# Two-layer transformer trunk with stick-breaking attention, gated branches and key-selected experts

A Trainium2 kernel in raw Bass, and a series of changes to it. Each change is traced through the code, then its result is given.

The kernel runs two layers, each with four head pairs of attention and further branches, a gated mix, an output projection and an expert stage. One instruction stream per engine works on fixed SBUF offsets, several of which alias, and on eight PSUM banks; weight tiles arrive in a four-slot ring and are split into a high and a low part for the matmuls. In each head pair the vector engine forms softplus values in `attS`, the pool engine masks their diagonal blocks, and the scalar and vector engines split them into `attSh` and `attSl`. The tensor engine then adds sums over these blocks into the scores in `att`, which the scalar engine exponentiates into `attW`. Every order between engines, and between a vector engine write and that engine's later read of it, comes from counting semaphores or from `link`, which waits for the instruction just issued.

## The inputs

The reference program's inputs, by name, type and shape:

~~~text
x: float32 [1, 512, 1024]
p: float32 [2, 1, 512, 256]
norm_mix: float32 [2, 1024]
w_in: float32 [2, 1024, 6656]
q_norm: float32 [2, 64]
k_norm: float32 [2, 64]
conv_w: float32 [2, 3, 512]
pool_w: float32 [2, 4, 128, 128]
pool_scale: float32 [2, 512]
w_branch: float32 [2, 3, 512, 1024]
w_out: float32 [2, 1024, 1024]
norm_ffn: float32 [2, 1024]
w_query: float32 [2, 1024, 2048]
sub_keys: float32 [2, 8, 2, 128, 128]
expert_u: float32 [2, 16384, 1024]
expert_v: float32 [2, 16384, 1024]
norm_ple: float32 [2, 1024]
w_ple_gate: float32 [2, 1024, 1024]
w_ple_proj: float32 [2, 256, 1024]
~~~

## The kernel

This version passes the check below. Parts that the changes do not touch are left out, as marked.

~~~python
import concourse.bass as bass
from concourse import mybir
from contextlib import ExitStack, contextmanager
P = 128
D, SEQ, DEPTH = 1024, 512, 2
DC = D // P
DH, SCALE_ROOT = 64, 8.0
NBLK = SEQ // P
PAIRS = 4
GROUPS = 4
NB = 3
HP, NK, TOPK = 16, 128, 16
PH = HP // 2
SLOTS = PH * TOPK
EPS = 1e-6
RING, RAW, AHEAD = 8, 4, 4
EG = 4
NG = NK // EG
MT = 3
M = MT * P
N_MIX = 0
N_GATE = N_MIX + 8 * PAIRS
N_BR = N_GATE + NB * DC
N_OUT = N_BR + NB * DC // 2
N_QRY = N_OUT + DC
N_U = N_QRY + HP
N_V = N_U + NK
N_PT = N_V + NK
N_PLE = N_PT + 4
T = N_PLE + DC
assert T % RING == 0 and N_U % RING == 4 and N_V % RING == 4
EARLY = 15
LAST_E = 2 * (EARLY - 1)
X_ODD = N_U + EARLY * EG
X_END = X_ODD + 12 * (EARLY - 1)
assert X_END + 7 * EG == N_PT and NG == 2 * EARLY + 2
TURNS = ((12, 8), (12, 19), (9, 29))
HOT_E, POOL_E, LAST_T = 36, 124, 116
EXP_TAIL = 110
V_MIX = 0
V_BR = V_MIX + 8 * PAIRS
V_OUT = V_BR + NB * DC
V_QRY = V_OUT + DC
V_ADD = V_QRY + HP
V_ALL = V_ADD + DC
X_READ = (NB + 2) * (DC - 1)
A_U = NB * DC
EARLY_PJ = 4
A_PLE = A_U + NK
A_ALL = A_PLE + DC
assert V_ALL % 4 == 0
C_GAIN = 0
C_QG = C_GAIN + DEPTH * 3 * DC
C_KG = C_QG + DEPTH
C_CW = C_KG + DEPTH
C_PS = C_CW + DEPTH * GROUPS * 3
C_WIN = C_PS + DEPTH * GROUPS
C_CNT = C_WIN + GROUPS
C_EPS = C_CNT + GROUPS * 16
C_QEPS = C_EPS + 1
NVEC = C_QEPS + 1
TB = 32
NTB = M // TB
QUADS = M // 4
HOT_END = HOT_E + QUADS * 2 // 3
HOT_PARTS = ((HOT_E, (EARLY * EG - HOT_E) // 8), (EARLY * EG, (HOT_END - EARLY * EG) // 8))
assert TB // 4 == DC and HOT_END < EXP_TAIL < LAST_T and (POOL_E - AHEAD) % 8 == 0
def quads_at(e):
    k = (e - HOT_E) % 8
    first = (e - HOT_E) // 8 * 12 + k // 2 * 3 + k % 2 * 2
    return range(first, first + 2 - k % 2)
DVE_LAYER, DVE_PAIR, DVE_TURN = 213, 14, 2
LOWEST = -3.0e38
class Steps:
    def __init__(self, eng, sem, passed):
        self.eng, self.sem, self.base, self.k, self.passed = eng, sem, 0, 0, passed
    def link(self, ins, apart=False):
        self.k += 1
        ins.then_inc(self.sem, 1)
        self.eng.wait_ge(self.sem, self.base + self.k)
        if apart:
            self.eng.sem_inc(self.passed, 1)
# ... lines 83 to 90 left out
def trunk_kernel(nc, xT, stream, keys, vec, out):
    f32, f32r, u32 = mybir.dt.float32, mybir.dt.float32r, mybir.dt.uint32
    ALU, ACT, AX = mybir.AluOpType, mybir.ActivationFunctionType, mybir.AxisListType
    gate_table = nc.dram_tensor("gate_table", (NTB, P, NK * TB), f32, kind="Internal").ap()
    early = nc.dram_tensor("early", (P, NK, SEQ), f32, kind="Internal").ap()
# ... lines 96 to 98 left out
    def area(size):
        top[0] += size
        return top[0] - size
    def sb(name, off, shape, dt=f32):
        return nc.alloc_sbuf_tensor_at(name, shape, dt, offset=off)
    KB = 1024
# ... lines 105 to 133 left out
    def packed(name, off, dt=f32):
        return [sb(f"{name}{s}", off + 4 * sum(SEQ - z * P for z in range(s)), [P, SEQ - s * P], dt) for s in range(NBLK)]
    attS = [packed(f"attS{h}_", o_r + 5 * KB * h) for h in range(2)]
    attSl = [packed(f"attSl{h}_", o_r + 5 * KB * h, f32r) for h in range(2)]
    attW = [packed(f"attW{h}_", o_r + 5 * KB * h) for h in range(2)]
    attSh = [packed(f"attSh{h}_", o_r + (10 + 5 * h) * KB, f32r) for h in range(2)]
    rest = [sb(f"rest{h}", o_r + 20 * KB + 3 * KB * h, [P, 3 * P]) for h in range(2)]
    restl = [sb(f"restl{h}", o_r + 20 * KB + 3 * KB * h, [P, 3 * P], f32r) for h in range(2)]
    resth = [sb(f"resth{h}", o_r + 43 * KB // 2 + 3 * KB * h, [P, 3 * P], f32r) for h in range(2)]
    vT = sb("vT", o_t + 33 * KB // 2, [P, SEQ])
    qrs = sb("qrs", o_r + 20 * KB, [P, SEQ])
    ksq = sb("ksq", o_r + 22 * KB, [P, SEQ])
    qb = sb("qb", o_r + 24 * KB, [P, SEQ])
    kb = sb("kb", o_r + 26 * KB, [P, SEQ])
    vb = sb("vb", o_r + 28 * KB, [P, NBLK, P])
    ccb = sb("ccb", o_r + 30 * KB, [P, SEQ])
# ... lines 150 to 155 left out
    BR = sb("BR", o_b, [P, NB, GROUPS, SEQ])
# ... lines 157 to 163 left out
    SC = sb("SC", o_t, [P, NBLK, HP, NK])
# ... lines 165 to 182 left out
    LB = sb("LB", o_r + 24 * KB, [P, 2, 4, 2, NK], f32r)
# ... lines 184 to 204 left out
    with ctx:
        banks = ctx.enter_context(nc.psum_tensor("banks", [P, 8, SEQ], f32))
# ... lines 207 to 211 left out
        def sem(name):
            return ctx.enter_context(nc.semaphore(name))
# ... lines 214 to 234 left out
        v_turned, v_ready = sem("v_turned"), sem("v_ready")
        def two(name):
            return [sem(f"{name}{h}") for h in range(2)]
        z_ready, abs_ready, ln_ready, sp_ready = two("z_ready"), two("abs_ready"), two("ln_ready"), two("sp_ready")
        sp_masked, arg_ready, w_ready, w_masked = two("sp_masked"), two("arg_ready"), two("w_ready"), two("w_masked")
        sp_hi, sp_lo, signs_ready = two("sp_hi"), two("sp_lo"), sem("signs_ready")
        rest_begun, rest_ready, rest_hi, rest_lo = two("rest_begun"), two("rest_ready"), two("rest_hi"), two("rest_lo")
        pv_ready, pv_taken = sem("pv_ready"), sem("pv_taken")
        pooled, pooled_hi, pooled_lo = sem("pooled"), sem("pooled_hi"), sem("pooled_lo")
        br_hi, br_lo, mix_ready, mix_hi, mix_lo = sem("br_hi"), sem("br_lo"), sem("mix_ready"), sem("mix_hi"), sem("mix_lo")
        sc_high = sem("sc_high")
        keys_hi, keys_lo, qh_ready, scores_out, sc_ready = sem("keys_hi"), sem("keys_lo"), sem("qh_ready"), sem("scores_out"), sem("sc_ready")
        top_ready, ex_ready, slots_ready, turned, tabs_ready = sem("top_ready"), sem("ex_ready"), sem("slots_ready"), sem("turned"), sem("tabs_ready")
        found_ready = sem("found_ready")
# ... lines 249 to 257 left out
        def score_bank(k):
            return 6 if k == HP - 2 else 4 - k % 2 * 2
        def late_bank(m):
            return bank[(1, 0, 7, 3)[m - EARLY_PJ]]
        def apart(eng):
            eng.sem_inc(passed, 1)
        def number(l, k, i=0):
            return l * T + i * 8 + k, l * (T // RAW) + i * 2 + k // RAW
        def width(k):
            k = k % T
            return P if k < N_GATE and k % 8 == 7 else SEQ if k in (N_PT, N_PT + 1) else 1024
        @block.sync
        def _(sp):
            def load(n, at):
                for r in range(RAW):
                    sp.wait_ge(lo_split, n + (r + 1))
                    sp.dma_start(raw[r][:, :], stream[bass.ds(at + r, 1), :, :].rearrange("a p n -> (a p) n"))\
                      .then_inc(raw_in[r], 16)
# ... lines 276 to 295 left out
        def _(pool):
# ... lines 297 to 308 left out
            pool.affine_select(out=negtri[:, :], in_=negones[:, :], compare_op=ALU.is_ge, fill=0.0,
                               base=0, pattern=[[-1, P]], channel_multiplier=1).then_inc(const_ready, 1)
            def keep_later(buf, sb_, done):
                d = buf[sb_][:, 0:P]
                pool.affine_select(out=d, in_=d, compare_op=ALU.is_gt, fill=0.0,
                                   base=0, pattern=[[1, P]], channel_multiplier=-1).then_inc(done, 1)
            def gather_squares(o):
                pool.wait_ge(sq_ready, o * DC + 2)
                pool.tensor_tensor(sqs[:, :], sq[:, 0, :], sq[:, 1, :], ALU.add).then_inc(sq_used, 2)
                for c in range(2, DC - 1):
                    pool.wait_ge(sq_ready, o * DC + c + 1)
                    pool.wait_ge(sq_used, 2 + o * DC + c)
                    pool.tensor_tensor(sqs[:, :], sqs[:, :], sq[:, c % 2, :], ALU.add).then_inc(sq_used, 1)
            gather_squares(0)
            with pool.Fori(0, DEPTH) as l:
                with pool.Fori(0, PAIRS) as b:
                    a = l * (4 * PAIRS) + b * 4
                    for h in range(2):
                        for i, s in enumerate(reversed(range(NBLK))):
                            pool.wait_ge(sp_ready[h], a + i + 1)
                            apart(pool)
                            if s == 1:
                                pool.affine_select(out=rest[h][:, 0:P], in_=attS[h][s][:, 0:P], compare_op=ALU.is_gt, fill=0.0,
                                                   base=0, pattern=[[1, P]], channel_multiplier=-1).then_inc(rest_begun[h], 1)
                            keep_later(attS[h], s, sp_masked[h])
                    for h in range(2):
                        for i, s in enumerate(reversed(range(NBLK))):
                            pool.wait_ge(w_ready[h], a + i + 1)
                            apart(pool)
                            keep_later(attW[h], s, w_masked[h])
                gather_squares(l * 3 + 1)
                def split(k, i=0):
                    n = l * T + i * 8 + k
                    pool.wait_ge(hi_split, n + 1)
                    pool.tensor_tensor(lo[k % RING][:, :], raw[k % RAW][:, :], hi[k % RING][:, :].bitcast(f32),
                                       ALU.subtract).then_inc(lo_split, 1)
                pool.wait_ge(lo_split, RAW + l * T + N_U + AHEAD)
                apart(pool)
# ... lines 347 to 349 left out
                def cells(q):
                    apart(pool)
                    pool.indirect_dma_start(hval[:, q:q + 1], None, early_cells,
                                            bass.IndirectOffsetOnAxis(tail_h[:, q:q + 1], 0)).then_inc(h_in[q // 4 % 2], 16)
                def rows(j):
                    if j >= 4:
                        pool.wait_ge(axpy_done, l * SLOTS + (j - 2))
                    apart(pool)
                    pool.indirect_dma_start(vrow[j % 4][:, :], None, stream_rows,
                                            bass.IndirectOffsetOnAxis(tail_v[:, j:j + 1], 0)).then_inc(vrow_in[j % 4], 16)
# ... lines 360 to 374 left out
        def _(act):
# ... lines 376 to 382 left out
            def split(l, k, i=0):
                n, turn = number(l, k, i)
                w = width(k)
                act.wait_ge(raw_in[k % RAW], turn * 16 + 16)
                act.wait_ge(tile_done, n + 1)
                act.activation(hi[k % RING][:, 0:w], raw[k % RAW][:, 0:w], ACT.Copy).then_inc(hi_split, 1)
            def square(l, k, c):
                if k == 0:
# ... lines 391 to 397 left out
            def round_h(l, k, c):
                gain = vt[:, bass.ds(l * (3 * DC) + C_GAIN + k * DC + c, 1)]
                act.activation(xh[:, c, :], hT[:, c, :], ACT.Copy, scale=gain).then_inc(xh_ready, 1)
            def root(l, k):
                act.wait_ge(sq_used, 2 + (l * 3 + k) * DC + DC)
                act.activation(rs[k][:, :], bank[6][:, :], ACT.Sqrt, scale=1.0 / D, bias=vt[:, C_EPS:C_EPS + 1])\
                   .then_inc(root_ready, 1)
# ... lines 405 to 416 left out
            act.wait_ge(const_ready, 1)
            act.activation(tri_r[:, :], negtri[:, :], ACT.Copy).then_inc(signs_ready, 1)
            act.activation(ones_r[:, :], negones[:, :], ACT.Copy).then_inc(signs_ready, 1)
            with act.Fori(0, DEPTH) as l:
                root(l, 0)
                act.wait_ge(scale_ready, l + 1)
                act.activation(rs2[:, :], rs[0][:, :], ACT.Square).then_inc(square_ready, 1)
                with act.Fori(0, PAIRS) as b:
# ... lines 425 to 440 left out
                    def decay(h):
                        for i, s in enumerate(in_turn):
                            act.wait_ge(abs_ready[h], a + i + 1)
                            act.activation(attS[h][s][:, :], attS[h][s][:, :], ACT.Exp, scale=-1.0)\
                               .then_inc(exp_ready[h], 1)
                    def logs(h):
                        for i, s in enumerate(reversed(range(NBLK))):
                            act.wait_ge(exp_ready[h], a + (1, 3, 3, 4)[i])
                            act.activation(attS[h][s][:, :], attS[h][s][:, :], ACT.Ln, bias=1.0)\
                               .then_inc(ln_ready[h], 1)
                    def high_sums(h):
                        for i, s in enumerate(reversed(range(NBLK))):
                            act.wait_ge(sp_masked[h], a + i + 1)
                            act.activation(attSh[h][s][:, :], attS[h][s][:, :], ACT.Copy).then_inc(sp_hi[h], 1)
                        act.wait_ge(rest_begun[h], l * PAIRS + b + 1)
                        act.wait_ge(rest_ready[h], l * PAIRS + b + 1)
                        act.activation(resth[h][:, :], rest[h][:, :], ACT.Copy).then_inc(rest_hi[h], 1)
                    def weights(h):
                        act.wait_ge(arg_ready[h], l * PAIRS + b + 1)
                        for s in reversed(range(NBLK)):
                            act.activation(attW[h][s][:, :], att[h][s], ACT.Exp).then_inc(w_ready[h], 1)
                    decay(0)
                    logs(0)
# ... lines 464 to 470 left out
                    weights(1)
                    act.wait_ge(pooled, l * PAIRS + b + 1)
                    act.activation(ph[:, :], pv[:, :], ACT.Copy).then_inc(pooled_hi, 1)
                    split(l, 9, b)
                    split(l, 10, b)
# ... lines 476 to 478 left out
                def squash(j, m):
                    act.wait_ge(gate_scaled, 2 + l * (NB * DC) + j * DC + m + 1)
                    g = G3[:, bass.ds(j, 1), m, :].rearrange("p a t -> p (a t)")
                    act.activation(g, g, ACT.Sigmoid).then_inc(act_evac, 1)
# ... lines 483 to 489 left out
                for c in range(GROUPS):
                    act.wait_ge(x_read, l * X_READ + (NB - 1) * (DC - 1) + c + 1)
                    act.activation(brh[:, 0, c, :], BR[:, 0, c, :], ACT.Copy).then_inc(br_hi, 1)
                squash(NB - 1, DC - 1)
                split(l, N_GATE + DC - 1 + AHEAD, NB - 1)
                for j in range(NB):
# ... lines 496 to 499 left out
                    for c in range(GROUPS if j else 0):
                        act.activation(brh[:, j % 2, c, :], BR[:, j, c, :], ACT.Copy).then_inc(br_hi, 1)
                    if j > 0:
                        for k in range(DC // 2):
                            split(l, N_BR + (j - 1) * (DC // 2) + k + AHEAD)
                for m in range(DC):
                    if m % 2 == 0:
                        split(l, N_BR + DC + m // 2 + AHEAD)
                    act.wait_ge(mix_ready, l * DC + m + 1)
                    act.activation(mh[:, m, :], G3[:, 0, m, :], ACT.Copy).then_inc(mix_hi, 1)
                for m in range(DC):
                    split(l, N_OUT + m + AHEAD)
# ... lines 512 to 517 left out
                act.wait_ge(keys_in, l * 16 + 16)
                act.activation(keyhl[:, :, 0, :], keyraw[:, :, :], ACT.Copy).then_inc(keys_hi, 1)
                def take_scores(l, k):
                    act.wait_ge(scores_out, l * HP + k + 1)
                    for z in range(2):
                        part = bank[score_bank(k) + z][:, :].rearrange("p (c h k) -> p c h k", h=2, k=NK)
                        out = act.activation(SC[:, z * 2:z * 2 + 2, k, :], part[:, :, 0, :], ACT.Copy)
                    out.then_inc(sc_high, 1)
                def round_xn(c):
                    act.wait_ge(xn_ready, l * DC + c + 1)
                    if c < DC - 1:
                        act.wait_ge(x_read, l * X_READ + NB * (DC - 1) + c + 1)
                    act.activation(xh[:, c, :], xn[c][:, :], ACT.Copy).then_inc(xh_ready, 1)
# ... lines 531 to 556 left out
                def even(e):
                    return e // EG * 2 * EG + e % EG
                def odd(e):
                    return even(e - EARLY * EG) + EG
                def exponents(c):
                    act.wait_ge(top_ready, l * NBLK + c + 1)
                    act.activation(ex[:, :, :], ex[:, :, :], ACT.Exp, scale=rsT[:, c:c + 1]).then_inc(ex_ready, 1)
# ... lines 564 to 589 left out
                def fetch(g, r, u):
                    act.dma_start(gb[:, u, :, :],
                                  gate_table[:, :, bass.ds(g * (EG * TB), EG * TB)].rearrange("b p n -> p b n"))\
                       .then_inc(gate_in[u], 16)
                    act.dma_start(eb[:, u, :, :], early[:, bass.ds(g * EG, EG), 0:M]).then_inc(early_in[u], 16)
                def high(g, u):
                    act.wait_ge(a_ready, l * NG + g + 1)
                    act.activation(ah[:, u, :, :], af[:, :, :], ACT.Copy).then_inc(ah_ready, 1)
# ... lines 598 to 630 left out
                def take_pj(m):
                    act.wait_ge(v_out, l * EARLY_PJ + m + 1)
                    act.activation(pj[:, m, :], bank[6 + m % 2][:, :], ACT.Copy).then_inc(pj_out, 1)
                def added(c):
                    act.wait_ge(dve_evac, 4 + l * V_ALL + V_ADD + c + 1)
                    round_h(l, 2, c)
# ... lines 637 to 658 left out
                def reround(c):
                    act.wait_ge(x_read, l * X_READ + (NB + 1) * (DC - 1) + c + 1)
                    round_h(l + 1, 0, c)
# ... lines 662 to 679 left out
        def _(dve):
# ... lines 681 to 690 left out
            def split(l, k, i=0):
                n, _ = number(l, k, i)
                w = width(k)
                dve.wait_ge(hi_split, n + 1)
                dve.tensor_tensor(lo[k % RING][:, 0:w], raw[k % RAW][:, 0:w],
                                  hi[k % RING][:, 0:w].bitcast(f32), ALU.subtract).then_inc(lo_split, 1)
            def inverse(l, k):
                dve.wait_ge(root_ready, l * 3 + k + 1)
                ins = dve.reciprocal(rs[k][:, :], rs[k][:, :])
                link(ins)
            def low_h(l, k, c, n):
                gain = vt[:, bass.ds(l * (3 * DC) + C_GAIN + k * DC + c, 1)]
                dve.wait_ge(xh_ready, n + c + 1)
                dve.scalar_tensor_tensor(xl[:, c, :], hT[:, c, :], gain, xh[:, c, :].bitcast(f32),
                                         ALU.mult, ALU.subtract).then_inc(xl_ready, 1)
            dve.wait_ge(vec_in, 16)
            dve.wait_ge(const_ready, 1)
# ... lines 708 to 715 left out
            with steps.loop(DEPTH, DVE_LAYER) as l:
# ... lines 717 to 720 left out
                with steps.loop(PAIRS, DVE_PAIR) as b:
                    n0 = l * T + b * 8 + RING
                    s1 = l * PAIRS + b
                    def taken(n):
                        dve.wait_ge(dve_evac, 4 + l * V_ALL + b * 8 + n)
                    dve.wait_ge(tile_done, n0 + 1)
                    dve.tensor_tensor(qb[:, :], bank[0][:, :], rs[0][:, :], ALU.mult).then_inc(dve_evac, 1)
                    split(l, 4, b)
                    dve.wait_ge(tile_done, n0 + 2)
                    dve.tensor_tensor(kb[:, :], bank[1][:, :], rs[0][:, :], ALU.mult).then_inc(dve_evac, 1)
                    dve.wait_ge(qk_root, s1 * 2 + 1)
                    link(dve.reciprocal(qrs[:, :], qrs[:, :]))
                    dve.scalar_tensor_tensor(qb[:, :], qb[:, :], vt[:, bass.ds(l + C_QG, 1)], qrs[:, :],
                                             ALU.mult, ALU.mult).then_inc(qk_ready, 1)
                    dve.wait_ge(tile_done, n0 + 3)
                    dve.tensor_tensor(vT[:, :], bank[4][:, :], rs[0][:, :], ALU.mult).then_inc(dve_evac, 1)
                    dve.wait_ge(qk_root, s1 * 2 + 2)
                    link(dve.reciprocal(ksq[:, :], ksq[:, :]))
                    dve.scalar_tensor_tensor(kb[:, :], kb[:, :], vt[:, bass.ds(l + C_KG, 1)], ksq[:, :],
# ... lines 740 to 742 left out
                    def magnitudes(h):
                        for n, s in zip((2, 2, 3, 4), in_turn):
                            dve.wait_ge(z_ready[h], a + n)
                            dve.tensor_scalar(attS[h][s][:, :].bitcast(u32), att[h][s].bitcast(u32),
                                              0x7FFFFFFF, None, ALU.bitwise_and).then_inc(abs_ready[h], 1)
                    def softplus(h):
                        for i, s in enumerate(reversed(range(NBLK))):
                            dve.wait_ge(ln_ready[h], a + i + 1)
                            dve.scalar_tensor_tensor(attS[h][s][:, :], att[h][s], 0.0,
                                                     attS[h][s][:, :], ALU.max, ALU.add).then_inc(sp_ready[h], 1)
                    def add_rests(h):
                        dve.wait_ge(sp_masked[h], a + 3)
                        link(dve.tensor_tensor(rest[h][:, P:], attS[h][1][:, P:], attS[h][2][:, :], ALU.add))
                        dve.tensor_tensor(rest[h][:, 2 * P:], rest[h][:, 2 * P:], attS[h][3][:, :], ALU.add)\
                           .then_inc(rest_ready[h], 1)
                    def low_sums(h):
                        for i, s in enumerate(reversed(range(NBLK))):
                            dve.wait_ge(sp_hi[h], a + i + 1)
                            dve.tensor_tensor(attSl[h][s][:, :], attS[h][s][:, :],
                                              attSh[h][s][:, :].bitcast(f32), ALU.subtract).then_inc(sp_lo[h], 1)
                        dve.wait_ge(rest_hi[h], s1 + 1)
                        dve.tensor_tensor(restl[h][:, :], rest[h][:, :], resth[h][:, :].bitcast(f32),
                                          ALU.subtract).then_inc(rest_lo[h], 1)
                    def pool_tokens():
                        taken(4)
                        for w in range(GROUPS):
                            link(dve.tensor_tensor(pw[:, w + 1, 16:], pw[:, w, 16:], pw[:, w, 16 - (1 << w):16 + SEQ - (1 << w)],
                                                   ALU.add))
                        total = pw[:, bass.ds(b + 1, 1), :].rearrange("p a t -> p (a t)")
                        dve.wait_ge(arg_ready[0], s1 + 1)
                        link(dve.scalar_tensor_tensor(pv[:, :], total[:, 16:], vt[:, bass.ds(b + C_WIN, 1)], pw[:, 0, 16:],
                                                      ALU.mult, ALU.subtract))
                        link(dve.tensor_tensor(pfirst[:, :], total[:, 16:32], vt[:, bass.ds(b * 16 + C_CNT, 16)], ALU.mult))
                        dve.tensor_tensor(pv[:, 0:16], pfirst[:, :], pw[:, 0, 16:32], ALU.subtract).then_inc(pooled, 1)
                    magnitudes(0)
                    magnitudes(1)
                    dve.wait_ge(tile_done, n0 + 4)
                    dve.tensor_tensor(pw[:, 0, 16:], bank[0][:, :], rs[0][:, :], ALU.mult).then_inc(dve_evac, 1)
                    softplus(0)
                    add_rests(0)
                    low_sums(0)
                    split(l, 6, b)
                    dve.wait_ge(tile_done, n0 + 5)
                    dve.wait_ge(square_ready, l + 1)
                    dve.tensor_tensor(ccb[:, :], bank[1][:, :], rs2[:, :], ALU.mult).then_inc(dve_evac, 1)
                    softplus(1)
                    add_rests(1)
                    low_sums(1)
                    split(l, 7, b)
                    pool_tokens()
                    dve.wait_ge(v_turned, s1 + 1)
                    dve.tensor_copy(vb[:, :, :].rearrange("p s c -> p (s c)"), bank[2][:, :]).then_inc(v_ready, 1)
                    split(l, 8, b)
                    dve.wait_ge(pooled_hi, s1 + 1)
                    dve.tensor_tensor(pl[:, :], pv[:, :], ph[:, :].bitcast(f32), ALU.subtract).then_inc(pooled_lo, 1)
                    taken(5)
                    dve.wait_ge(tile_done, n0 + 6)
                    dve.tensor_tensor(uc[:, 2:2 + SEQ], bank[0][:, :], ccb[:, :], ALU.mult).then_inc(dve_evac, 1)
                    taken(6)
                    y = BR[:, 1, bass.ds(b, 1), :].rearrange("p a t -> p (a t)")
                    def tap(j):
                        return vt[:, bass.ds(l * (GROUPS * 3) + b * 3 + (C_CW + j), 1)]
                    link(dve.tensor_scalar(y, uc[:, 0:SEQ], tap(0), None, ALU.mult))
                    split(l, 9, b)
                    for j in range(1, 3):
                        link(dve.scalar_tensor_tensor(y, uc[:, j:j + SEQ], tap(j), y, ALU.mult, ALU.add))
                    link(dve.tensor_tensor(y, y, rs[0][:, :], ALU.mult))
                    dve.wait_ge(tile_done, n0 + 7)
                    dve.tensor_tensor(y, bank[1][:, :], y, ALU.mult).then_inc(dve_evac, 1)
                    dve.wait_ge(pv_ready, s1 + 1)
                    dve.tensor_copy(BR[:, 0, bass.ds(b, 1), :].rearrange("p a t -> p (a t)"), bank[2][:, :])\
                       .then_inc(pv_taken, 1)
                    split(l, 10, b)
                    dve.wait_ge(tile_done, n0 + 8)
                    dve.tensor_scalar(BR[:, 2, bass.ds(b, 1), :].rearrange("p a t -> p (a t)"), bank[3][:, :],
                                      vt[:, bass.ds(l * GROUPS + b + C_PS, 1)], None, ALU.mult).then_inc(dve_evac, 1)
                    split(l, 11, b)
                def scale_gate(j, m):
                    dve.wait_ge(tile_done, RING + l * T + N_GATE + j * 8 + m + 1)
                    dve.tensor_tensor(G3[:, bass.ds(j, 1), m, :].rearrange("p a t -> p (a t)"), bank[4 + m % 2][:, :],
                                      rs[0][:, :], ALU.mult).then_inc(gate_scaled, 1)
# ... lines 824 to 827 left out
                def branch_low(j):
                    for c in range(GROUPS):
                        dve.wait_ge(br_hi, (l * NB + j) * GROUPS + c + 1)
                        dve.tensor_tensor(brl[:, j % 2, c, :], BR[:, j, c, :], brh[:, j % 2, c, :].bitcast(f32), ALU.subtract)\
                           .then_inc(br_lo, 1)
                def mixed_low(m):
                    dve.wait_ge(mix_hi, l * DC + m + 1)
                    dve.tensor_tensor(ml[:, m, :], G3[:, 0, m, :], mh[:, m, :].bitcast(f32), ALU.subtract).then_inc(mix_lo, 1)
                for m in range(DC - 1):
                    scale_gate(NB - 1, m)
# ... lines 838 to 842 left out
                for j in range(NB):
                    for m in range(DC):
# ... lines 845 to 856 left out
                        if j:
# ... lines 858 to 861 left out
                            else:
                                add.then_inc(mix_ready, 1)
                                if m:
                                    mixed_low(m - 1)
                mixed_low(DC - 1)
                for m in range(DC):
                    dve.wait_ge(tile_done, RING + l * T + N_OUT + m + 1)
                    dve.tensor_tensor(hT[:, m, :], hT[:, m, :], bank[m % 2][:, :], ALU.add).then_inc(dve_evac, 1)
                    if m < DC - 1:
                        split(l, N_OUT + m + AHEAD)
                    low_h(l, 1, m, l * (4 * DC) + DC)
                split(l, N_OUT + DC - 1 + AHEAD)
                dve.wait_ge(keys_hi, l + 1)
                dve.tensor_tensor(keyhl[:, :, 1, :], keyraw[:, :, :], keyhl[:, :, 0, :].bitcast(f32), ALU.subtract).then_inc(keys_lo, 1)
                def low_xn(c):
                    dve.wait_ge(xh_ready, l * (4 * DC) + 2 * DC + c + 1)
                    dve.tensor_tensor(xl[:, c, :], xn[c][:, :], xh[:, c, :].bitcast(f32), ALU.subtract).then_inc(xl_ready, 1)
                def take_scores(k):
                    dve.wait_ge(sc_high, l * HP + k + 1)
                    for z in range(2):
                        part = bank[score_bank(k) + z][:, :].rearrange("p (c h k) -> p c h k", h=2, k=NK)
                        out = dve.tensor_tensor(SC[:, z * 2:z * 2 + 2, k, :], SC[:, z * 2:z * 2 + 2, k, :], part[:, :, 1, :], ALU.add)
                    out.then_inc(sc_ready, 1)
# ... lines 885 to 917 left out
                    def batch(n, op):
                        for j in range(n):
                            last = op(j)
                        link(last, True)
                    def sc(j):
                        return SC[:, c, j, :]
# ... lines 924 to 933 left out
                    def cd(j):
                        return cand[:, j, :, :].rearrange("p a b -> p (a b)")
# ... lines 936 to 968 left out
                def one_hots(n):
# ... lines 970 to 972 left out
                    dve.tensor_tensor(found[:, u, :, :, :], iota[:, :].unsqueeze(1).unsqueeze(1).to_broadcast(two),
                                      tabs[:, 0:2, cut].unsqueeze(3).to_broadcast(two), ALU.is_equal).then_inc(found_ready, 1)
                    if n >= 2:
                        add_low(n - 2)
# ... lines 977 to 981 left out
                def add_low(n):
                    t, q = n // DC, n % DC
                    dve.wait_ge(staged, l * QUADS + (n + 1))
                    cells = stage[t % 2][:, :, q * 4:q * 4 + 4]
                    dve.tensor_tensor(cells, cells, hot_pair[n % 2][:, 0], ALU.add).then_inc(hot_added, 1)
                for n in range(QUADS):
                    one_hots(n)
# ... lines 989 to 994 left out
                def flat(t):
                    return t.rearrange("p (h k) -> p h k", k=TOPK)
# ... lines 997 to 1009 left out
                def gated(g, u, turn):
                    dve.wait_ge(gate_in[u], l * (NG * 8) + turn * 16)
                    dve.wait_ge(early_in[u], l * (NG * 8) + turn * 16)
                    dve.tensor_tensor(af[:, :, :].rearrange("p k (b t) -> p k b t", t=TB),
                                      eb[:, u, :, :].rearrange("p k (b t) -> p k b t", t=TB),
                                      gb[:, u, :, :].rearrange("p b (k t) -> p k b t", t=TB), ALU.mult).then_inc(a_ready, 1)
                def low(g, u):
                    dve.wait_ge(ah_ready, l * NG + g + 1)
                    dve.tensor_tensor(al[:, u, :, :], af[:, :, :], ah[:, u, :, :].bitcast(f32), ALU.subtract)\
                       .then_inc(al_ready, 1)
                def begin(g, u, turn):
                    dve.wait_ge(al_ready, l * NG + g)
                    gated(g, u, turn)
                def period(i, z, prep=True, opens=False, taken=False):
# ... lines 1024 to 1028 left out
                        split(l, k0, i)
                        low(g, 1 - z)
                        split(l, k0 + 1, i)
                        begin(g + 1, z, i + (1 + z))
                        split(l, k0 + 2, i)
                        split(l, k0 + 3, i)
                    if taken:
                        low(g, 1 - z)
                    dve.wait_ge(h_in[z], l * (SLOTS * 8) + i * 64 + 64)
                    link(dve.tensor_tensor(aval[:, z, :], hval[:, bass.ds(i * 8 + z * 4, 4)],
                                           tail_g[:, bass.ds(i * 8 + z * 4, 4)], ALU.mult))
                    for r in range(4):
                        if taken:
                            split(l, k0 + r, i)
                        dve.wait_ge(vrow_in[r], l * (SLOTS * 4) + i * 32 + (z * 16 + 16))
                        dve.wait_ge(axpy_done, l * SLOTS + i * 8 + (z * 4 + r + 1))
                        dve.scalar_tensor_tensor(acc[:, :], vrow[r][:, :], aval[:, z, r:r + 1], acc[:, :],
                                                 ALU.mult, ALU.add).then_inc(axpy_done, 1)
                        if not opens and not taken:
                            split(l, k0 + r, i)
                        if prep and r == 1 and not opens and not taken:
                            low(g, 1 - z)
                dve.wait_ge(lo_split, RAW + l * T + N_U + POOL_E)
                apart(dve)
                for e in range(POOL_E, NK + AHEAD):
                    split(l, N_U + e)
                    if e == LAST_T + 10:
# ... lines 1056 to 1071 left out
                def add_values(c):
                    dve.wait_ge(turned_back, l * DC + c + 1)
                    dve.tensor_tensor(hT[:, c, :], hT[:, c, :], bank[2 * c % 6 + c // 3 % 2][:, :], ALU.add).then_inc(dve_evac, 1)
                def low_value(c):
                    low_h(l, 2, c, l * (4 * DC) + 3 * DC)
# ... lines 1077 to 1096 left out
                def low_next(c):
                    low_h(l + 1, 0, c, (l + 1) * (4 * DC))
                for m in range(DC):
# ... lines 1100 to 1108 left out
                    link(dve.tensor_tensor(pj[:, m, :], pj[:, m, :] if m < EARLY_PJ else late_bank(m)[:, :], ge[:, m % 2, :], ALU.mult))
                    dve.tensor_tensor(hT[:, m, :], hT[:, m, :], pj[:, m, :], ALU.add).then_inc(ple_added, 1)
                    if m < DC - 2:
                        split(l, N_PLE + m + AHEAD)
# ... lines 1113 to 1117 left out
        def _(pe):
# ... lines 1119 to 1122 left out
            def three(out_ap, w, mov_h, mov_l, first, last):
                slot, a = w
                for i, (st, mv) in enumerate(((hi, mov_h), (hi, mov_l), (lo, mov_h))):
                    ins = pe.matmul(out_ap, st[slot][:, a:a + P], mv, start=first and i == 0, stop=last and i == 2)
                return ins
            def dense(l, k, out_ap, mov, i=0, after=None, half=None, late=None, signal=False):
                if half != 1:
                    pe.wait_ge(lo_split, RAW + l * T + i * 8 + k + 1)
# ... lines 1131 to 1140 left out
            def last_sums(o):
                pe.wait_ge(sq_used, 2 + o * DC + DC - 1)
                pe.matmul(bank[6][:, :], ones[:, :], sqs[:, :], start=True, stop=False, skip_group_check=True)
                pe.wait_ge(sq_ready, o * DC + DC)
                pe.matmul(bank[6][:, :], ones[:, :], sq[:, 1, :], start=False, stop=True,
                          skip_group_check=True).then_inc(sq_used, 1)
            with pe.Fori(0, DEPTH) as l:
                def pair(b, first):
                    s1 = l * PAIRS + b
                    v0 = l * V_ALL + b * 8
                    def taken(n):
                        pe.wait_ge(dve_evac, v0 + 4 + n)
                    def mix(k, to, half=None):
                        opening = first and k == 0
                        dense(l, k, bank[to][:, :], (xh, xl), b, (xl_ready, l * (4 * DC)) if opening else None, half,
                              late=l * 3 if opening else None)
                    def ssq(z):
                        pe.wait_ge(qk_sq, s1 * 2 + z + 1)
                        pe.matmul(bank[2 + z][:, :], headones[:, :], ksq[:, :], start=True, stop=True).then_inc(qk_ssq, 1)
                    def score(h, s, opens):
                        r = h * DH
                        pe.matmul(att[h][s], kb[r:r + DH, s * P:(s + 1) * P], qb[r:r + DH, s * P:SEQ],
                                  start=opens, stop=True, skip_group_check=True).then_inc(z_ready[h], 1)
                    def remain(h):
                        for i, s in enumerate(reversed(range(NBLK))):
                            pe.wait_ge(sp_lo[h], s1 * 4 + i + 1)
                            for j in range(s, NBLK if s else 1):
                                for part in (attSh, attSl):
                                    ins = pe.matmul(att[h][s][:, (j - s) * P:], (tri_r if j == s else ones_r)[:, :],
                                                    part[h][j][:, :], start=False, stop=True, skip_group_check=True)
                        pe.wait_ge(rest_lo[h], s1 + 1)
                        for part in (resth, restl):
                            ins = pe.matmul(att[h][0][:, P:], ones_r[:, :], part[h][:, :], start=False, stop=True,
                                            skip_group_check=True)
                        ins.then_inc(arg_ready[h], 1)
                    def weigh_both():
                        for h in range(2):
                            pe.wait_ge(w_masked[h], s1 * 4 + 4)
                        for s in range(NBLK):
                            for h in range(2):
                                r = h * DH
                                ins = pe.matmul(bank[2][r:r + DH, s * P:SEQ], vb[:, s, r:r + DH], attW[h][s][:, :],
                                                start=s == 0, stop=s == NBLK - 1, skip_group_check=True)
                        return ins
                    taken(-2)
                    mix(0, 0)
                    taken(0)
                    mix(1, 1)
                    pe.wait_ge(pv_taken, s1 + 1)
                    if not first:
                        ssq(0)
# ... lines 1192 to 1200 left out
                    taken(3)
                    pe.wait_ge(qk_ready, s1 * 2 + 2)
                    for s in in_turn:
                        for h in range(2):
# ... lines 1205 to 1209 left out
                    remain(1)
                    pe.wait_ge(w_ready[0], s1 * 4 + 4)
                    for s in range(NBLK):
                        ins = pe.transpose(bank[2][:, s * P:(s + 1) * P], vT[:, s * P:(s + 1) * P], ident[:, :])
                    ins.then_inc(v_turned, 1)
                    taken(5)
                    mix(6, 1)
                    pe.wait_ge(v_ready, s1 + 1)
                    weigh_both().then_inc(pv_ready, 1)
                    pe.wait_ge(pooled_lo, s1 + 1)
                    pe.wait_ge(lo_split, RAW + l * T + b * 8 + 8)
                    three(bank[3][:, :], (7, 0), ph[:, :], pl[:, :], True, True).then_inc(tile_done, 1)
                pair(0, True)
                with pe.Fori(1, PAIRS) as b:
# ... lines 1224 to 1228 left out
                for j in range(NB):
                    for m in range(DC):
# ... lines 1231 to 1234 left out
                        for c in range(GROUPS):
                            if m == 0:
                                pe.wait_ge(br_lo, (l * NB + j) * GROUPS + c + 1)
                            ins = three(bank[m % 2][:, :], (k % RING, (m % 2 * GROUPS + c) * P), brh[:, j % 2, c, :],
                                        brl[:, j % 2, c, :], c == 0, c == GROUPS - 1)
                        ins.then_inc(tile_done if m % 2 else half_out, 1)
                for m in range(DC):
                    pe.wait_ge(dve_evac, 4 + l * V_ALL + V_OUT + m - 1)
# ... lines 1243 to 1268 left out
                def experts(e, n, i=0):
                    for k in range(e, e + n):
                        pe.wait_ge(act_evac, l * A_ALL + A_U + i * 8 + k + 1)
                        dense(l, N_U + k, bank[4 + k % 2][:, :], (xh, xl), i, (xl_ready, l * (4 * DC) + 2 * DC) if k == 0 else None)
                def turn_slots(c):
                    pe.wait_ge(slots_ready, l * MT + c + 1)
                    for z in range(3):
                        ins = pe.transpose(bank[6][:, z * P:(z + 1) * P], slot3[:, z, :, :].rearrange("p h k -> p (h k)"),
                                           ident[:, :])
                    ins.then_inc(turned, 1)
# ... lines 1279 to 1386 left out
def _tiles(w):
    k, n = w.shape
    return w.reshape(k // P, P, n // P, P).transpose(2, 1, 0, 3).reshape(n // P, P, -1)
# ... lines 1390 to 1409 left out
def kernel(**inputs):
# ... lines 1411 to 1432 left out
    aps = [nc.dram_tensor(f"in_{k}", v.shape, mybir.dt.from_np(v.dtype), kind="ExternalInput").ap() for k, v in ins.items()]
    out = nc.dram_tensor("out_0", (P, DC, SEQ), mybir.dt.float32, kind="ExternalOutput").ap()
# ... lines 1435 to 1439 left out
~~~

## The check

Each version is built for the chip and then run in the instruction-level simulator with its race detector on. The run must end, and the outputs must be finite and agree with the reference within bounds. A version can fail by a data race (a PSUM bank conflict among them), a semaphore race, a deadlock, NaN or inf, wrong values, a read of memory that it has not written, or a refusal by the build. The simulator fills memory that was never written with NaN and refuses most reads of bytes that still belong to an earlier tile.

## Change 1, to the kernel above

~~~diff
--- before.py
+++ after.py
@@ -69,7 +69,7 @@
     k = (e - HOT_E) % 8
     first = (e - HOT_E) // 8 * 12 + k // 2 * 3 + k % 2 * 2
     return range(first, first + 2 - k % 2)
-DVE_LAYER, DVE_PAIR, DVE_TURN = 213, 14, 2
+DVE_LAYER, DVE_PAIR, DVE_TURN = 205, 12, 2
 LOWEST = -3.0e38
 class Steps:
     def __init__(self, eng, sem, passed):
@@ -140,6 +140,9 @@
     rest = [sb(f"rest{h}", o_r + 20 * KB + 3 * KB * h, [P, 3 * P]) for h in range(2)]
     restl = [sb(f"restl{h}", o_r + 20 * KB + 3 * KB * h, [P, 3 * P], f32r) for h in range(2)]
     resth = [sb(f"resth{h}", o_r + 43 * KB // 2 + 3 * KB * h, [P, 3 * P], f32r) for h in range(2)]
+    late = [sb(f"late{h}", o_r + 26 * KB + 2 * KB * h, [P, 2 * P]) for h in range(2)]
+    latel = [sb(f"latel{h}", o_r + 26 * KB + 2 * KB * h, [P, 2 * P], f32r) for h in range(2)]
+    lateh = [sb(f"lateh{h}", o_r + 27 * KB + 2 * KB * h, [P, 2 * P], f32r) for h in range(2)]
     vT = sb("vT", o_t + 33 * KB // 2, [P, SEQ])
     qrs = sb("qrs", o_r + 20 * KB, [P, SEQ])
     ksq = sb("ksq", o_r + 22 * KB, [P, SEQ])
@@ -239,6 +242,7 @@
         sp_masked, arg_ready, w_ready, w_masked = two("sp_masked"), two("arg_ready"), two("w_ready"), two("w_masked")
         sp_hi, sp_lo, signs_ready = two("sp_hi"), two("sp_lo"), sem("signs_ready")
         rest_begun, rest_ready, rest_hi, rest_lo = two("rest_begun"), two("rest_ready"), two("rest_hi"), two("rest_lo")
+        late_begun, late_ready, late_hi, late_lo = two("late_begun"), two("late_ready"), two("late_hi"), two("late_lo")
         pv_ready, pv_taken = sem("pv_ready"), sem("pv_taken")
         pooled, pooled_hi, pooled_lo = sem("pooled"), sem("pooled_hi"), sem("pooled_lo")
         br_hi, br_lo, mix_ready, mix_hi, mix_lo = sem("br_hi"), sem("br_lo"), sem("mix_ready"), sem("mix_hi"), sem("mix_lo")
@@ -327,9 +331,10 @@
                         for i, s in enumerate(reversed(range(NBLK))):
                             pool.wait_ge(sp_ready[h], a + i + 1)
                             apart(pool)
-                            if s == 1:
-                                pool.affine_select(out=rest[h][:, 0:P], in_=attS[h][s][:, 0:P], compare_op=ALU.is_gt, fill=0.0,
-                                                   base=0, pattern=[[1, P]], channel_multiplier=-1).then_inc(rest_begun[h], 1)
+                            if s in (1, 2):
+                                first_block, begun = (rest[h], rest_begun[h]) if s == 1 else (late[h], late_begun[h])
+                                pool.affine_select(out=first_block[:, 0:P], in_=attS[h][s][:, 0:P], compare_op=ALU.is_gt, fill=0.0,
+                                                   base=0, pattern=[[1, P]], channel_multiplier=-1).then_inc(begun, 1)
                             keep_later(attS[h], s, sp_masked[h])
                     for h in range(2):
                         for i, s in enumerate(reversed(range(NBLK))):
@@ -452,6 +457,9 @@
                         for i, s in enumerate(reversed(range(NBLK))):
                             act.wait_ge(sp_masked[h], a + i + 1)
                             act.activation(attSh[h][s][:, :], attS[h][s][:, :], ACT.Copy).then_inc(sp_hi[h], 1)
+                        act.wait_ge(late_begun[h], l * PAIRS + b + 1)
+                        act.wait_ge(late_ready[h], l * PAIRS + b + 1)
+                        act.activation(lateh[h][:, :], late[h][:, :], ACT.Copy).then_inc(late_hi[h], 1)
                         act.wait_ge(rest_begun[h], l * PAIRS + b + 1)
                         act.wait_ge(rest_ready[h], l * PAIRS + b + 1)
                         act.activation(resth[h][:, :], rest[h][:, :], ACT.Copy).then_inc(rest_hi[h], 1)
@@ -752,14 +760,18 @@
                                                      attS[h][s][:, :], ALU.max, ALU.add).then_inc(sp_ready[h], 1)
                     def add_rests(h):
                         dve.wait_ge(sp_masked[h], a + 3)
-                        link(dve.tensor_tensor(rest[h][:, P:], attS[h][1][:, P:], attS[h][2][:, :], ALU.add))
-                        dve.tensor_tensor(rest[h][:, 2 * P:], rest[h][:, 2 * P:], attS[h][3][:, :], ALU.add)\
-                           .then_inc(rest_ready[h], 1)
+                        dve.tensor_tensor(late[h][:, P:], attS[h][2][:, P:], attS[h][3][:, :], ALU.add).then_inc(late_ready[h], 1)
+                        dve.wait_ge(late_ready[h], s1 + 1)
+                        dve.tensor_tensor(rest[h][:, P:], attS[h][1][:, P:], late[h][:, :], ALU.add).then_inc(rest_ready[h], 1)
+                        dve.wait_ge(rest_ready[h], s1 + 1)
                     def low_sums(h):
                         for i, s in enumerate(reversed(range(NBLK))):
                             dve.wait_ge(sp_hi[h], a + i + 1)
                             dve.tensor_tensor(attSl[h][s][:, :], attS[h][s][:, :],
                                               attSh[h][s][:, :].bitcast(f32), ALU.subtract).then_inc(sp_lo[h], 1)
+                        dve.wait_ge(late_hi[h], s1 + 1)
+                        dve.tensor_tensor(latel[h][:, :], late[h][:, :], lateh[h][:, :].bitcast(f32),
+                                          ALU.subtract).then_inc(late_lo[h], 1)
                         dve.wait_ge(rest_hi[h], s1 + 1)
                         dve.tensor_tensor(restl[h][:, :], rest[h][:, :], resth[h][:, :].bitcast(f32),
                                           ALU.subtract).then_inc(rest_lo[h], 1)
@@ -1164,10 +1176,13 @@
                     def remain(h):
                         for i, s in enumerate(reversed(range(NBLK))):
                             pe.wait_ge(sp_lo[h], s1 * 4 + i + 1)
-                            for j in range(s, NBLK if s else 1):
+                            for j in range(s, NBLK if s > 1 else s + 1):
                                 for part in (attSh, attSl):
                                     ins = pe.matmul(att[h][s][:, (j - s) * P:], (tri_r if j == s else ones_r)[:, :],
                                                     part[h][j][:, :], start=False, stop=True, skip_group_check=True)
+                        pe.wait_ge(late_lo[h], s1 + 1)
+                        for part in (lateh, latel):
+                            pe.matmul(att[h][1][:, P:], ones_r[:, :], part[h][:, :], start=False, stop=True, skip_group_check=True)
                         pe.wait_ge(rest_lo[h], s1 + 1)
                         for part in (resth, restl):
                             ins = pe.matmul(att[h][0][:, P:], ones_r[:, :], part[h][:, :], start=False, stop=True,
~~~

The change adds `late` buffers that pre-sum blocks two and three for `att[h][1]`, builds `rest` from them, and replaces a `link` with semaphore waits. Two things are to be checked: whether the vector engine's read of `late[h][:, 0:P]` is ordered after the `affine_select` that writes it, and whether `kb` and `vb` are dead while `late`, `lateh` and `latel` hold their bytes.

The pool engine writes `late[h][:, 0:P]` in its turn for `s = 2`, ahead of the second mask; the turn for `s = 1` gives the third `sp_masked[h]` increment. The vector engine waits for `a + 3`. The Trainium skill's GPSIMD page says a core finishes its share of one instruction before the next and an instruction completes once all eight cores have, so the third mask's increment follows that write. Columns `P:` are its own addition, awaited through `late_ready[h]`. The `rest_ready[h]` wait then finishes the reads of `attS` before `low_sums` overwrites it. Two links fewer per pair give 12 and 205.

`kb` holds 26 to 28 KB past `o_r`, `vb` 28 to 30. Both `magnitudes` calls end at `z_ready[h]` count `a + 4`, before `softplus(0)`, so all eight `score` reads of `kb` are over. The previous `weigh_both` reads of `vb` ended with the awaited `pv_ready`. `vb` and the next `kb` are written behind `v_turned`, whose transposes follow `remain(1)`; matmuls complete in program order. Both are dead meanwhile.

Verdict: it passes the check.

Result: the version passed the check.

## Change 2, on top of change 1

~~~diff
--- before.py
+++ after.py
@@ -1176,13 +1176,10 @@
                     def remain(h):
                         for i, s in enumerate(reversed(range(NBLK))):
                             pe.wait_ge(sp_lo[h], s1 * 4 + i + 1)
-                            for j in range(s, NBLK if s > 1 else s + 1):
+                            for j in range(s, NBLK if s else 1):
                                 for part in (attSh, attSl):
                                     ins = pe.matmul(att[h][s][:, (j - s) * P:], (tri_r if j == s else ones_r)[:, :],
                                                     part[h][j][:, :], start=False, stop=True, skip_group_check=True)
-                        pe.wait_ge(late_lo[h], s1 + 1)
-                        for part in (lateh, latel):
-                            pe.matmul(att[h][1][:, P:], ones_r[:, :], part[h][:, :], start=False, stop=True, skip_group_check=True)
                         pe.wait_ge(rest_lo[h], s1 + 1)
                         for part in (resth, restl):
                             ins = pe.matmul(att[h][0][:, P:], ones_r[:, :], part[h][:, :], start=False, stop=True,
~~~

The change makes `remain` add blocks two and three into `att[h][1]` directly again, removing its `late_lo` wait and the matmuls over `lateh` and `latel`, which are still computed. Two things are to be checked: whether the `lateh` and `latel` writes are still ordered before `kb` and `vb` next take those bytes, and whether each column block of `att[h][1]` receives every term once.

`lateh[h]` is written by the scalar engine, and the vector engine waits for `late_hi[h]` before it writes `latel[h]`. In `low_sums` that write precedes the one to `restl[h]`, whose increment is `rest_lo[h]`; the vector queue is first in, first out. `remain` still waits for `rest_lo[h]` at `s1 + 1`. The transposes that raise `v_turned` follow `remain(1)`, and the vector engine waits for `v_turned` before its `tensor_copy` into `vb`. The next write of `kb` is later on the same queue, in the following pair. Both reuses therefore stand behind the `lateh` and `latel` writes, although `late_lo[h]` has no waiter.

`att[h][1]` has 384 columns. For `s = 1` the loop now runs `j` = 1, 2, 3, with outputs from columns 0, 128 and 256, so its three column blocks receive one, two and three source blocks, each as `attSh` and `attSl`. The matmuls over `lateh` and `latel`, which carried blocks two and three, are removed, so each term arrives once. `sp_lo[h]` at `s1 * 4 + 3` covers all these sources.

Verdict: it passes the check.

Result: the version passed the check.

## Change 3, to the kernel above

~~~diff
--- before.py
+++ after.py
@@ -751,7 +751,7 @@
                             dve.scalar_tensor_tensor(attS[h][s][:, :], att[h][s], 0.0,
                                                      attS[h][s][:, :], ALU.max, ALU.add).then_inc(sp_ready[h], 1)
                     def add_rests(h):
-                        dve.wait_ge(sp_masked[h], a + 3)
+                        dve.wait_ge(sp_masked[h], a + 2)
                         link(dve.tensor_tensor(rest[h][:, P:], attS[h][1][:, P:], attS[h][2][:, :], ALU.add))
                         dve.tensor_tensor(rest[h][:, 2 * P:], rest[h][:, 2 * P:], attS[h][3][:, :], ALU.add)\
                            .then_inc(rest_ready[h], 1)
~~~

The change lowers the count of `sp_masked[h]` that `add_rests` awaits before its first addition from `a + 3` to `a + 2`. Two things are to be checked: whether the `softplus` write of `attS[h][1][:, P:]` is known to be complete when `add_rests` reads it, and whether `a + 2` covers every `keep_later` mask on the columns that `add_rests` reads.

`softplus` writes the blocks in the order `s` = 3, 2, 1, 0, each write adding one to `sp_ready[h]`; `attS[h][1]` is the third. The pool engine masks in the same order, its second mask waiting for `sp_ready[h]` at `a + 2`. A wait for `sp_masked[h]` at `a + 2` therefore proves the vector engine's writes only through `s = 2`. The first addition in `add_rests` reads `attS[h][1][:, P:]`, and no `link` stands between it and the third write; the two waits there, for `ln_ready[h]` and `sp_masked[h]`, do not prove that write.

The mask for `s = 1` touches only columns `0:P`, which `add_rests` does not read from that block. The blocks it reads whole, `attS[h][2]` and `attS[h][3]`, are masked at counts `a + 2` and `a + 1`, so the masks are covered.

What is missing is the completion of the vector engine's own write. Already for head 0 the addition reads `attS[0][1]` unordered against it, a data race. On the chip the `s = 0` softplus stands between, and the Trainium skill's VectorE page reports that one intervening operation removed the stale reads it measured, but the check asks for an order that a wait proves.

Verdict: it fails with a data race.

Result: the version failed with a data race.

~~~text
RaceCondition: Single-core race (core 0)
READ(attS0_1_101) without proper synchronization with prior op WRITE(attS0_1_101) which is DVE instruction #37, but this READ is only synchronized with DVE instructions through #36.
Prior Instruction I-6598 : DVE TensorScalarPtr wait:S[ln_ready0]>=R[DVE_tmp_6571] out=[dt.float32@attS0_1_101_set:[[384, 128], [1, 384]]] in=[dt.float32@banks_set+3072:[[4096, 128], [1, 384]], 0, dt.float32@attS0_1_101_set:[[384, 128], [1, 384]]] op0=AluOpType.max reverse0=False op1=AluOpType.add reverse1=False apply_transpose=False is_tensor_scalar_addr=False is_scalar_tensor_tensor=True is_tensor_tensor_scan=False negate_second_output=False  update:S[sp_ready0]++1
[cut]
~~~
